# A change to a kernel

A Trainium2 kernel in raw Bass. Each change is traced through the code before it is run; then its result is given, and at the end why.

## The inputs

From the reference program:

~~~python
D_MODEL = 1024
BATCH = 1
SEQ = 512
DEPTH = 2
CHUNK = 64
N_MIXERS = 2
N_RWKV = (DEPTH + 1) // 2
N_MLSTM = DEPTH // 2
EPS = 1e-6
NEG = -1e30
RW_HEAD = 64
RW_HEADS = D_MODEL // RW_HEAD
LORA_W = 64
LORA_A = 64
LORA_G = 160
RW_SEGS = (D_MODEL, LORA_W, D_MODEL, D_MODEL, LORA_A, LORA_G)
RW_IN = sum(RW_SEGS)
GN_EPS = 64e-5
ML_HEADS = 8
ML_QK = D_MODEL // 2 // ML_HEADS
ML_V = D_MODEL // ML_HEADS
ML_QKW = 2 * ML_HEADS * ML_QK
ML_VW = ML_HEADS * ML_V
ML_IN = ML_QKW + 2 * ML_VW + 2 * ML_HEADS
CONV_W = 4
GATE_CAP = 15.0
D_FF = -(-(8 * D_MODEL) // (3 * 256)) * 256
N_RET_LAYERS = (DEPTH + 1) // 2
N_MLA_LAYERS = DEPTH // 2
ROPE_BASE = 10000.0
NORM_EPS = 1e-6
RET_HEADS = 4
RET_QK_DIM = D_MODEL // RET_HEADS
RET_V_DIM = 2 * RET_QK_DIM
RET_WIDTH = RET_HEADS * RET_V_DIM
RET_CHUNK = 128
MLA_HEADS = 16
MLA_NOPE = 128
MLA_ROPE = 64
MLA_V = 128
Q_LORA = 3 * D_MODEL // 4
KV_LORA = D_MODEL // 4
MLA_WIDTH = MLA_HEADS * MLA_V
Q_BLOCK = 128
PLE_DIM = 256
def setup_inputs(seed=0):
    out = dict(first_inputs(seed))
    for name, value in second_inputs(seed + 1).items():
        if name != "x":
            out[name + "_2"] = value
    return out
def setup_inputs(seed=0):
    import zlib
    import numpy as np
    out = dict(_drawn_inputs(seed))
    spreads = {}
    factors = {'rw_w2': 8.0,
     'rw_a0': 7.294,
     'rw_k_k': 6.302,
     'rw_k_a': 4.843,
     'rw_gn_w': 5.672,
     'rw_gn_b': 7.45,
     'ml_conv_b': 8.0,
     'ml_b_i': 23.401,
     'ml_hn_w': 4.421,
     'post_norm_g_2': 2.753,
     'ret_gn_g_2': 3.352,
     'mla_q_norm_g_2': 5.86,
     'mla_kv_norm_g_2': 3.603}
    for name, (base, spread) in spreads.items():
        noise = np.random.default_rng([zlib.crc32(name.encode()), seed]).standard_normal(out[name].shape)
        drawn = base * np.exp(spread * noise) if base else spread * noise
        out[name] = __import__('jax').numpy.asarray(drawn.astype(out[name].dtype))
    for name, factor in factors.items():
        out[name] = (out[name] * factor).astype(out[name].dtype)
    return out
~~~

## The kernel

This version passes the check below. Parts that the changes do not touch are left out, as marked.

~~~python
from contextlib import ExitStack
import numpy as np
import concourse.bass as bass
from concourse import mybir
F32 = mybir.dt.float32
F32R = mybir.dt.float32r
I32 = mybir.dt.int32
ALU = mybir.AluOpType
ACT = mybir.ActivationFunctionType
AX_X = mybir.AxisListType.X
P = 128
T = 512
D = 1024
KD = D // P
# ... lines 15 to 18 left out
SLOT = 2048
# ... lines 20 to 25 left out
MLA_HEADS, NOPE, ROPE, Q_LORA, KV_LORA, PLE = 16, 128, 64, 768, 256, 256
# ... lines 27 to 41 left out
        self.sem, self.n = sem, 0
# ... lines 43 to 60 left out
class Chip:
# ... lines 62 to 76 left out
        self.ones = self.keep("ones", [P, P])
        self.ident = self.keep("ident", [P, P])
# ... lines 79 to 86 left out
        self.bank = [ctx.enter_context(nc.psum_tensor(f"bank{n}", [P, 512], F32)) for n in range(8)]
        self.w_full = [self.sem(f"w_full{s}") for s in range(SLOTS)]
        self.pair_free = [self.sem(f"pair_free{s}") for s in range(2)]
        self.gemm_done = self.sem("gemm_done")
# ... lines 91 to 103 left out
    def tally(self, name):
        if name not in self.tallies:
            self.tallies[name] = Tally(self.sem(name))
        return self.tallies[name]
# ... lines 108 to 144 left out
    def keep_warm(self, pe, n, bank=7):
# ... lines 146 to 151 left out
    def wait_pair(self, pe, u, i=0):
        pe.wait_ge(self.pair_free[u % 2], 2 * (u // 2) + 4 * i)
    def pair(self, u):
        return self.bank[2 * (u % 2)], self.bank[2 * (u % 2) + 1]
    def wait_tile(self, eng, b, j, i=0):
        eng.wait_ge(self.gemm_done, 2 * b + j + 1 + 8 * i)
    def pe_features(self, pe, b0, u0, n, kt, rhs, before=None, split=None):
        cols = 2 * P
        def split_body(i, s):
            split.wait(pe, b0 + s, i)
            self.wait_pair(pe, u0 + s, i)
            parts = split.parts(b0 + s, kt, cols)
            for j in range(2):
                for k in range(kt):
                    if before and s == 0 and j == 0:
                        before(k)
                    mm = three(pe, self.pair(u0 + s)[j][:, :], parts, k, slice(j * P, (j + 1) * P), rhs(k),
                               k == 0, k == kt - 1)
                mm.then_inc(self.gemm_done, 1)
        if split:
            return by_four(pe, n, split_body)
        def body(i, s):
            self.wait_block(pe, b0 + s, i)
            self.wait_pair(pe, u0 + s, i)
            w = self.ring[:, (b0 + s) % SLOTS, 0:kt * cols].rearrange("p (k n) -> p k n", k=kt)
            for j in range(2):
                for k in range(kt):
                    if before and s == 0 and j == 0:
                        before(k)
                    mm = pe.matmul(self.pair(u0 + s)[j][:, :], w[:, k, j * P:(j + 1) * P], rhs(k),
                                   start=(k == 0), stop=(k == kt - 1))
                mm.then_inc(self.gemm_done, 1)
        by_four(pe, n, body)
    def pe_first(self, pe, b, u, kt, rhs, rounded, rest, split):
# ... lines 186 to 188 left out
        tiles = [(self.pair(u)[j][:, :], slice(j * P, (j + 1) * P)) for j in range(2)]
# ... lines 190 to 200 left out
    def pe_tokens(self, pe, b0, u0, n, kt, lhs, before=None, split=None, between=None):
        cols = 2 * P
        def split_body(i, s):
# ... lines 204 to 206 left out
            for j in range(2):
                for half in range(2):
                    tok = slice((2 * j + half) * P, (2 * j + half + 1) * P)
# ... lines 210 to 221 left out
        def body(i, s):
# ... lines 223 to 225 left out
            for j in range(2):
                for half in range(2):
                    for k in range(kt):
                        if before and s == 0 and j == 0 and half == 0:
                            before(k)
                        tok = (2 * j + half) * P
# ... lines 232 to 236 left out
    def pe_long(self, pe, b0, u0, tiles, halves, kt, rhs, before=None, split=None):
# ... lines 238 to 267 left out
def three(pe, out, parts, k, cols, moving, start, stop):
    (w_high, w_low), (x_high, x_low) = parts, moving
    pe.matmul(out, w_high[:, k, cols], x_high, start=start, stop=False)
    pe.matmul(out, w_high[:, k, cols], x_low, start=False, stop=False)
    return pe.matmul(out, w_low[:, k, cols], x_high, start=False, stop=stop)
class Split:
    def __init__(self, chip, b0, n, offset=None):
# ... lines 275 to 278 left out
    def high(self, act, b, i=0, cols=SLOT, behind=None):
        self.c.wait_block(act, b, i)
        if behind is not None:
            act.wait_ge(self.c.gemm_done, 2 * (behind + 1))
        elif b - self.b0 >= 2 or self.prefetched or not isinstance(i, int):
            act.wait_ge(self.c.gemm_done, 2 * (b - 1) + 8 * i)
        act.activation(self.high_buf[:, b % 2, 0:cols], self.c.ring[:, b % SLOTS, 0:cols], ACT.Copy)\
           .then_inc(self.rounded.sem, 1)
# ... lines 287 to 289 left out
    def low(self, pool, b, i=0, cols=SLOT):
        pool.wait_ge(self.rounded.sem, self.rounded.of(self.place(b)) + 4 * i)
        pool.tensor_tensor(self.c.ring_low[:, b % SLOTS, 0:cols], self.c.ring[:, b % SLOTS, 0:cols],
                           self.high_buf[:, b % 2, 0:cols].bitcast(F32), ALU.subtract).then_inc(self.rest.sem, 1)
    def wait(self, pe, b, i=0):
        pe.wait_ge(self.rest.sem, self.rest.of(self.place(b)) + 4 * i)
    def parts(self, b, kt, cols):
        return [a[:, 0:kt * cols].rearrange("p (k n) -> p k n", k=kt)
# ... lines 298 to 305 stand in the diff
        self.gain, self.shift, self.bank = gain, shift, chip.bank[bank]
        self.rstd = rstd if rstd is not None else chip.keep("rstd", [P, T])
        self.steps = {}
        own = 0 if rooted else 1
        for name, k in (("squared", own * tiles), ("mean_square", own), ("root", own), ("rstd_ready", own),
                        ("scaled", tiles if shift or high else 0), ("rounded", tiles if high else 0), ("normed", tiles)):
# ... lines 312 to 320 left out
    def square(self, act, ready=None):
        for k in range(self.tiles):
            if ready:
                ready(k)
            act.activation(self.sq(k), self.src(k), ACT.Square).then_inc(self.squared[0], 1)
    def root_and_round(self, act, each=None):
        if not self.rooted:
            act.wait_ge(self.mean_square[0], self.mean_square[1] + 1)
            act.activation(self.rstd[:, :], self.bank[:, :], ACT.Sqrt, bias=self.c.eps[:, :],
                           scale=1.0 / (self.tiles * P)).then_inc(self.root[0], 1)
# ... lines 331 to 342 left out
    def tensor(self, pe):
        for k in range(self.tiles):
            pe.wait_ge(self.squared[0], self.squared[1] + k + 1)
# ... lines 346 to 351 stand in the diff
            dve.reciprocal(self.rstd[:, :], self.rstd[:, :]).then_inc(self.rstd_ready[0], 1)
            dve.wait_ge(self.rstd_ready[0], self.rstd_ready[1] + 1)
        sem = self.scaled[0] if self.shift or self.high else self.normed[0]
        def rest(k):
            dve.wait_ge(self.rounded[0], self.rounded[1] + k + 1)
            high = self.high(k).bitcast(F32)
            if self.shift:
                dve.scalar_tensor_tensor(out=self.low(k), in0=self.dst(k), scalar=self.shift(k), in1=high,
                                         op0=ALU.add, op1=ALU.subtract).then_inc(self.normed[0], 1)
            else:
                dve.tensor_tensor(self.low(k), self.dst(k), high, ALU.subtract).then_inc(self.normed[0], 1)
# ... lines 363 to 372 left out
    def wait(self, eng, k):
        eng.wait_ge(self.normed[0], self.normed[1] + k + 1)
    def wait_high(self, eng, k):
        eng.wait_ge(self.rounded[0], self.rounded[1] + k + 1)
class Step:
    def __init__(self, chip, name, results, tally=None):
        tally = tally or chip.step_tally()
        self.name, self.sem, self.base = name, tally.sem, tally.take(results)
    def of(self, k):
        return self.base + k + 1
class Load:
    def __init__(self, chip):
        tally = chip.load_tally()
        self.sem = tally.sem
# ... lines 387 to 389 left out
        self.split, self.b0, self.norm = split, b0, norm
        split.prefetched = True
        chip.entries[chip.phase] = self
class Tail:
    def __init__(self, chip, offset, u):
        self.c, self.u, self.phase = chip, u, chip.phase
        self.sq = chip.over("tail_squares", [P, 2, T], F32, offset)
        self.acc = chip.over("tail_sum", [P, T], F32, offset + 8 * T)
        self.cols = chip.over("tail_cols", [P, T // P], F32, offset + 12 * T)
        self.root_table = chip.over("root_table", [P, 1], F32, offset + 12 * T + 32)
        self.rstd = chip.bank[5]
        self.squared, self.added = Step(chip, "tail_squared", KD), Step(chip, "tail_added", KD - 2)
        self.mean, self.root, self.inverse, self.spread = (Step(chip, "tail_" + n, 1)
                                                           for n in ("mean", "root", "inverse", "spread"))
        chip.tail = self
# ... lines 405 to 420 left out
    def add(self, dve, n):
        dve.wait_ge(self.squared.sem, self.squared.of(n))
        if n >= 2:
            dve.wait_ge(self.added.sem, self.added.of(n - 2))
        dve.tensor_tensor(self.acc[:, :], self.acc[:, :], self.sq[:, n % 2, :], ALU.add).then_inc(self.added.sem, 1)
    def tensor(self, pe):
        c, tok = self.c, lambda j: slice(j * P, (j + 1) * P)
        pe.wait_ge(self.added.sem, self.added.of(KD - 3))
        for j in range(T // P):
            pe.matmul(c.bank[4][:, j:j + 1], self.acc[:, tok(j)], c.ones[:, 0:1], start=(j == 0), stop=False)
        c.keep_warm(pe, 1)
        pe.wait_ge(self.squared.sem, self.squared.of(KD - 1))
        for j in range(T // P):
            mm = pe.matmul(c.bank[4][:, j:j + 1], self.sq[:, (KD - 1) % 2, tok(j)], c.ones[:, 0:1],
                           start=False, stop=(j == T // P - 1))
        mm.then_inc(self.mean.sem, 1)
        c.keep_warm(pe, 2)
        pe.wait_ge(self.inverse.sem, self.inverse.of(0))
        for j in range(T // P):
            mm = pe.matmul(c.bank[5][:, tok(j)], self.cols[:, j:j + 1].to_broadcast([P, P]), c.ident[:, :],
                           start=True, stop=True)
        mm.then_inc(self.spread.sem, 1)
        c.keep_warm(pe, 8)
# ... lines 444 to 469 left out
        self.split, self.b0, self.gain, self.high, self.low = split, b0, gain, high, low
        self.rounded, self.rest = (Step(chip, name, KD, chip.tally(f"{name}{chip.phase % 2}"))
                                   for name in ("entry_rounded", "entry_rest"))
        split.prefetched = True
        chip.entries[chip.phase] = self
    def parts(self, k):
        return self.high(k), self.low(k)
    def wait(self, pe, k):
        pe.wait_ge(self.rest.sem, self.rest.of(k))
# ... lines 479 to 485 left out
        self.sq = chip.over("tail_squares", [P, n, 2, T], F32, offset + 4 * n * T)
        self.squared, self.added = Step(chip, "tail_squared", n * KD), Step(chip, "tail_added", n * (KD - 2))
        self.mean = Step(chip, "tail_mean", n)
        chip.tail = self
# ... lines 490 to 492 left out
        nxt, S = self.next(), len(self.scales)
# ... lines 494 to 501 left out
        nxt, S = self.next(), len(self.scales)
# ... lines 503 to 514 left out
        S = len(self.scales)
# ... lines 516 to 521 left out
    def tensor(self, pe):
        pass
# ... lines 524 to 548 left out
MIX_ROW = {"r": 0, "w": 1, "k": 2, "v": 3, "a": 4, "g": 5}
# ... lines 550 to 560 left out
        chip.floor = chip.top
# ... lines 562 to 570 left out
def sum_heads(chip, pe, out, n, products, cols=slice(0, T)):
# ... lines 572 to 577 left out
        mm = pe.matmul(out[h * HEAD:(h + 1) * HEAD, :], chip.ident[g, col + h:col + h + 1].to_broadcast([32, HEAD]),
                       rows[g, :], start=True, stop=True)
# ... lines 580 to 598 left out
    for here, old in ((two[:, :, 0:4:3, :], f.kb), (two[:, :, 1:3, :], f.k)):
# ... lines 600 to 621 left out
def rwkv_project(chip):
    chip.limit = SBUF
# ... lines 624 to 658 left out
    b_r, b_k = chip.take_blocks(2), chip.take_blocks(4)
    b_wa, b_g, b_l, b_v = (chip.take_blocks(n) for n in (1, 1, 1, 4))
    u_r, u_k, u_wa, u_g, u_l, u_v = (chip.take_groups(n) for n in (4, 4, 1, 1, KD, 4))
    split = Split(chip, b_r, 6, offset=f.cum_offset)
# ... lines 663 to 667 left out
    squared, total_of, mean, root, inverse, spread_root = (Step(chip, "rw_norm", n) for n in (KD, KD - 1, 1, 1, 1, 1))
    unit, shift_mm, shift = Step(chip, "rw_unit", KD), Step(chip, "rw_shift_mm", 4), Step(chip, "rw_shift", 4)
    summed, scale, normed = Step(chip, "rw_summed", 8), Step(chip, "rw_scale", 4), Step(chip, "rw_normed", KD)
    part, mixed = Step(chip, "rw_part", 6 * KD), Step(chip, "rw_mixed", 6 * KD)
    x_rounded, x_rest = Step(chip, "rw_mix_rounded", 3 * KD), Step(chip, "rw_mix_rest", 3 * KD)
    first_done, low = Step(chip, "rw_first_done", 4), Step(chip, "rw_low", 2)
# ... lines 674 to 678 left out
    first, zeroed = Step(chip, "rw_first", 1), Step(chip, "rw_zeroed", 1)
# ... lines 680 to 686 left out
    def tensor(pe):
# ... lines 688 to 706 left out
        def tok(j):
            return slice(j * P, (j + 1) * P)
# ... lines 709 to 723 left out
        parts = [[a[:, n, :].rearrange("p (k n) -> p k n", k=KD) for a in (w_first_high, w_first_low)]
                 for n in range(2)]
        def first(k, n):
# ... lines 727 to 801 left out
    def scalar(act):
# ... lines 803 to 826 left out
        def mix(s, k):
            act.wait_ge(normed.sem, normed.of(k))
            row = MIX_ROW[s] * KD + k
# ... lines 830 to 921 left out
    def vector(dve):
# ... lines 923 to 942 left out
        def mix(s, k):
            row = MIX_ROW[s] * KD + k
# ... lines 945 to 1050 left out
            sp.dma_start(w_first[:, n, :], chip.io["first"][n]).then_inc(w_in[n].sem, 16)
        for i in range(4):
            chip.load(sp, b_sh + i)
            sp.dma_start(scales[i // 2][:, i % 2, :], chip.io["first"][2 + i]).then_inc(scale_in[i].sem, 16)
# ... lines 1055 to 1068 left out
    def __init__(self, chip, name, per, pairs=KD, named=False):
        self.per = per
        self.step = Step(chip, "ch_" + name, per * pairs, chip.tally("ch_" + name) if named else None)
        self.sem = self.step.sem
    def wait(self, eng, p, k=None):
        eng.wait_ge(self.sem, self.step.of(p * self.per + (self.per - 1 if k is None else k)))
def rwkv_chunks(chip):
# ... lines 1076 to 1080 left out
    chip.top = chip.x_offset
# ... lines 1082 to 1084 left out
    chip.top = low_top
# ... lines 1086 to 1097 left out
    chip.top = f.e_offset + 4 * NC_ * (2 * CHUNK + 1)
# ... lines 1099 to 1103 left out
    f.sq = chip.over("sq", [P, KD, T], F32, chip.x_offset)
# ... lines 1105 to 1108 left out
    chip.entries[chip.phase] = f
# ... lines 1110 to 1126 left out
    US = 2 * (NC_ - 1)
    gs_mm, os_mm = per("state_mm", 1, US - 2), per("state_out_mm", 1, US)
    base, grew, state = per("state_base", 1, US - 2), per("state_grew", 1, US - 2), per("state", 1, US)
    os_out, summed, late = per("state_out", 1, US - 4), per("state_summed", 1, US - 2), per("state_late", 1, 4)
    f.sq_done = per("state_square", 1, NC_ - 1)
    b_g = chip.take_blocks(1)
# ... lines 1133 to 1173 left out
    def tensor(pe):
# ... lines 1175 to 1286 left out
        def turned(n):
# ... lines 1288 to 1897 left out
    chip.limit = SBUF - 8 * SLOT
    f = chip.rwkv
    rows = chip.keep("gn_rows", [P, T])
# ... lines 1901 to 1938 left out
        parts = [[a[:, :].rearrange("p (k n) -> p k n", k=KD)
                  for a in (chip.w_high[:, (b_o + s) % 2, :], chip.ring_low[:, (b_o + s) % SLOTS, :])] for s in range(2)]
# ... lines 1941 to 1966 left out
        for n, cols in enumerate(halves):
# ... lines 1968 to 1988 left out
        for n, cols in enumerate(halves):
# ... lines 1990 to 2028 left out
    chip.floor = chip.base_floor
    return tensor, scalar, vector, gpsimd, sync
def residual(chip, dve, b0, u0, gain, tail, second_half=None):
# ... lines 2032 to 2051 left out
        self.summed, self.joined = Step(chip, "seven_summed", 4 * n), Step(chip, "seven_joined", 2 * n)
# ... lines 2053 to 2109 left out
    def low(self, dve, d, i):
        dve.wait_ge(self.summed.sem, self.summed.of(4 * d + (2 if i in (self.A11, self.S1) else 3)))
        dve.wait_ge(self.rounded.sem, self.rounded.of(7 * d + i))
        dve.tensor_tensor(self.place(d, i, 1), self.place(d, i, 0), self.high_place(d, i).bitcast(F32), ALU.subtract)\
           .then_inc(self.rest.sem, 1)
    def high(self, act, d, i):
        if i in (self.A11, self.A12):
            self.c.wait_block(act, self.blocks[d])
        elif i == self.A22:
            self.c.wait_block(act, self.blocks[d] + 1)
        else:
            n = {self.S1: 0, self.S2: 1, self.S3: 2, self.S4: 3}[i]
            act.wait_ge(self.summed.sem, self.summed.of(4 * d + n))
        if i < self.S3 and self.behind[d] is not None:
            act.wait_ge(self.c.gemm_done, 2 * (self.behind[d] + i // 2) + 2)
        elif d:
            self.wait_done(act, d - 1, i)
        act.activation(self.high_place(d, i), self.place(d, i, 0), ACT.Copy).then_inc(self.rounded.sem, 1)
# ... lines 2128 to 2148 left out
        w_high, w_low, bank = self.high_place(d, i), self.place(d, i, 1), self.bank(d, name)
# ... lines 2150 to 2161 left out
    def tensor(self, pe, d, free_a, free_d, ready):
        free_a()
        ready(self.A11)
        self.product(pe, d, self.A11, "a", True)
        free_d()
        ready(self.S1)
        self.product(pe, d, self.S1, "d", True)
        pe.wait_ge(self.seeded.sem, self.seeded.of(3 * d))
        ready(self.S2)
        self.product(pe, d, self.S2, "b", False)
        ready(self.A12)
        self.product(pe, d, self.A12, "a", False)
        pe.wait_ge(self.seeded.sem, self.seeded.of(3 * d + 2))
        ready(self.S3)
        self.product(pe, d, self.S3, "c", False)
        ready(self.S4)
        self.product(pe, d, self.S4, "b", False)
        pe.wait_ge(self.joined.sem, self.joined.of(2 * d))
        ready(self.A22)
        self.product(pe, d, self.A22, "c", False)
# ... lines 2182 to 2225 left out
    def high(self, act, n):
        act.wait_ge(self.made.sem, self.made.of(n))
        if n == 3:
            self.freed(act)
        act.activation(self.x(n, "high"), self.x(n, "raw"), ACT.Copy).then_inc(self.rounded.sem, 1)
    def low(self, dve, n):
        dve.wait_ge(self.rounded.sem, self.rounded.of(n))
        if n < 2:
            dve.wait_ge(self.made.sem, self.made.of(2 * n + 1))
        if n == 3:
            self.freed(dve)
        dve.tensor_tensor(self.x(n, "low"), self.x(n, "raw"), self.x(n, "high").bitcast(F32), ALU.subtract)\
           .then_inc(self.rest.sem, 1)
# ... lines 2239 to 2267 left out
    first = Split(chip, b0, 2)
# ... lines 2269 to 2289 left out
    rows = [(chip.io["gains"][layer, 1, n // 4][:, n % 4, :], m + 40 + n) for n in range(KD)]
# ... lines 2291 to 2293 left out
    here = [chip.tally(f"ada_here{s}") for s in range(2)]
# ... lines 2295 to 2316 left out
        def parts(k):
            return h_high[:, k, :], h_low[:, k, :]
# ... lines 2319 to 2358 left out
        def high(d, half):
            act.wait_ge(product.sem, product.of(2 + 2 * d + half))
            act.activation(hidden_place(hid_high, d, half), product_of(half), ACT.Copy).then_inc(rounded.sem, 1)
# ... lines 2362 to 2460 left out
        def low(d, half):
            dve.wait_ge(rounded.sem, rounded.of(2 + 2 * d + half))
            dve.tensor_tensor(hidden_place(hid_low, d, half), product_of(half),
                              hidden_place(hid_high, d, half).bitcast(F32), ALU.subtract).then_inc(rest.sem, 1)
# ... lines 2465 to 2604 left out
def mlstm(chip):
    m = 48
    H = ML_HEADS
    ST = T // P
# ... lines 2609 to 2627 left out
    cols = chip.keep("token_cols", [P, 7, ST, 1])
    rows = chip.keep("gate_rows", [40, 5, T])
# ... lines 2630 to 2635 left out
    rows = range(ADA_EARLY, 40)
    here = [chip.tally(f"ada_here{s}") for s in range(2)]
# ... lines 2638 to 2644 left out
    b_g, u_g = chip.take_blocks(1), chip.take_groups(1)
# ... lines 2646 to 2648 left out
    split = Split(chip, b_qk, 17)
# ... lines 2650 to 2658 left out
    sq, den, power, factor = Step(chip, "ml_sq", ST * H), Step(chip, "ml_den", 5 * H), Step(chip, "ml_pow", 2 * H), \
        Step(chip, "ml_factor", H)
    scaled, t_mm = Step(chip, "ml_scaled", ST * H), Step(chip, "ml_t_mm", H)
    half, og_ready = Step(chip, "ml_half", 2), Step(chip, "ml_og", H)
    z_mul, z_rounded, z_ready = Step(chip, "ml_z_product", H), Step(chip, "ml_z_rounded", H), Step(chip, "ml_z", H)
# ... lines 2664 to 2676 left out
    def tensor(pe):
        def parts(k):
            return h_high[:, k, :], h_low[:, k, :]
# ... lines 2680 to 2725 left out
        def turn(hd):
# ... lines 2727 to 2776 left out
        for hd in range(H):
# ... lines 2778 to 2873 left out
        for hd in range(H):
# ... lines 2875 to 2944 left out
        for hd in range(H):
# ... lines 2946 to 2987 left out
        for hd in range(H):
# ... lines 2989 to 3038 left out
        for hd in range(H):
# ... lines 3040 to 3072 left out
    def __init__(self, chip, column, tables_first=False):
        self.chip, self.column = chip, column
# ... lines 3075 to 3116 left out
    def wait(self, eng):
        eng.wait_ge(self.ready.sem, self.ready.of(0))
class Post:
    def __init__(self, chip, y, split, b0, u0):
        self.y, self.split, self.b0, self.u0 = y, split, b0, u0
        chip.post, self.chip, self.phase = self, chip, chip.phase
    def next(self):
        return self.chip.entries[self.phase + 1]
def retention(chip):
    ST, RH = T // P, RET_HEADS
    VT = RET_V // P
    WIDE = [T - i * P for i in range(ST)]
# ... lines 3129 to 3146 left out
    turn = chip.keep("turned", [P, 4, T])
    sq = chip.over("o_squared", [P, VT, T], F32, turn_offset)
# ... lines 3149 to 3151 left out
    before = chip.tail
    b_g, u_g = chip.take_blocks(8), chip.take_groups(8)
    heads = [(chip.take_blocks(4), chip.take_groups(4)) for _ in range(RH)]
    b_o, u_o = chip.take_blocks(8), chip.take_groups(4)
    split = Split(chip, b_g, b_o + 8 - b_g)
    entry = RawEntry(chip, split, b_g, lambda n: chip.fold[:, n:n + 1], lambda n: h_high[:, n, :],
                     lambda n: h_low[:, n, :])
    both, roots, inverse = Step(chip, "ret_both", 1), Step(chip, "ret_in_root", 2), Step(chip, "ret_inverse", 2)
# ... lines 3160 to 3163 left out
    turned = Step(chip, "ret_turned", 4 * 8)
# ... lines 3165 to 3170 left out
    summed = Step(chip, "ret_summed", (VT - 1) * RH)
    root, recip = Step(chip, "ret_root", RH), Step(chip, "ret_rstd", RH)
    spread, rstd_ready = Step(chip, "ret_spread", RH), Step(chip, "ret_rstd_row", RH)
    scaled, z_ready = Step(chip, "ret_scaled", RH * VT), Step(chip, "ret_z", RH * VT)
    z_rounded, z_rest = Step(chip, "ret_z_rounded", RH * VT), Step(chip, "ret_z_rest", RH * VT)
    post = Post(chip, y, split, b_o, u_o)
    def tok(j):
        return slice(j * P, (j + 1) * P)
    def later(i):
        return slice(AT[i], AT[i] + WIDE[i])
    def tensor(pe):
        h_parts = entry.parts
# ... lines 3183 to 3215 left out
        def mean_square(hd):
# ... lines 3217 to 3236 left out
        for hd, (b, u) in enumerate(heads):
# ... lines 3238 to 3328 left out
        for hd, (b, u) in enumerate(heads):
# ... lines 3330 to 3446 left out
        def finish(hd, each=None):
# ... lines 3448 to 3463 left out
        for hd in range(RH):
# ... lines 3465 to 3487 left out
        self.split, self.b_p, self.u_p, self.b_g = split, b_p, u_p, b_g
        self.x_high, self.x_low, self.pp = x_high, x_low, pp
        self.p_in = chip.over("ple_in", [P, 2, T], F32, base)
        self.sq = chip.over("y_squares", [P, 2, T], F32, base + 8 * T)
# ... lines 3492 to 3503 left out
    def tensor(self, pe):
        chip = self.c
        pe.wait_ge(self.loaded.sem, self.loaded.landed)
        chip.wait_block(pe, self.b_p)
        w = chip.ring[:, self.b_p % SLOTS, :].rearrange("p (k n) -> p k n", k=2)
        for n in range(KD):
            u = self.u_p + n // 2
            if n % 2 == 0:
                chip.wait_pair(pe, u)
            for k in range(2):
                mm = pe.matmul(chip.pair(u)[n % 2][:, :], w[:, k, n * P:(n + 1) * P], self.p_in[:, k, :],
                               start=(k == 0), stop=(k == 1))
            mm.then_inc(self.proj.sem, 1)
            if n == 0:
                pe.wait_ge(self.added.sem, self.added.of(KD - 3))
                pe.matmul(chip.bank[4][:, :], chip.ones[:, :], self.acc[:, :], start=True, stop=False)
                pe.wait_ge(self.squared.sem, self.squared.of(KD - 1))
                pe.matmul(chip.bank[4][:, :], chip.ones[:, :], self.sq[:, (KD - 1) % 2, :], start=False, stop=True)\
                  .then_inc(self.mean.sem, 1)
        pe.wait_ge(self.proj.sem, self.proj.of(KD - 1))
        pe.sem_inc(chip.gemm_done, 2)
# ... lines 3525 to 3575 left out
        def add(k):
            dve.wait_ge(self.scaled.sem, self.scaled.of(k))
            dve.tensor_tensor(x[:, k, :], x[:, k, :], y[:, k, :], ALU.add).then_inc(self.x_ready.sem, 1)
        def low(k):
            dve.wait_ge(self.rounded.sem, self.rounded.of(k))
            dve.tensor_tensor(self.x_low[:, k, :], x[:, k, :], self.x_high[:, k, :].bitcast(F32), ALU.subtract)\
               .then_inc(self.rest.sem, 1)
# ... lines 3583 to 3592 left out
    def wait(self, pe, k):
        pe.wait_ge(self.rest.sem, self.rest.of(k))
    def wait_high(self, pe, k):
        pe.wait_ge(self.rounded.sem, self.rounded.of(k))
def ple(chip, layer):
# ... lines 3598 to 3608 left out
    prod, added = Step(chip, "ple_product", KD), Step(chip, "ple_added", KD)
# ... lines 3610 to 3613 left out
    def tensor(pe):
        def parts(k):
            return x_high[:, k, :], x_low[:, k, :]
        chip.pe_first(pe, b_g, u_g, KD, parts, lambda k: entry.wait_high(pe, k), lambda k: entry.wait(pe, k), split)
        chip.pe_features(pe, b_g + 1, u_g + 1, 3, KD, parts, split=split)
# ... lines 3619 to 3650 left out
def mla(chip):
    ST, H = T // P, MLA_HEADS
    SCALE = float(NOPE + ROPE) ** -0.5
    QT, CT = Q_LORA // P, KV_LORA // P
    h_offset = chip.top
    WIDE = [T - i * P for i in range(ST)]
# ... lines 3657 to 3660 left out
    c, c_high = chip.keep("latents", [P, QT + CT, T]), chip.keep("latents_high", [P, QT + CT, T], F32R)
    c_low = chip.over("latents_low", [P, QT + CT, T], F32R, c_offset)
# ... lines 3663 to 3665 left out
    kr_raw = chip.over("k_rope", [P, T], F32, chip.top)
    kr_low = chip.keep("k_rope_low", [P, T], F32R)
    first_turn = chip.over("turned_first", [P, 4, T], F32, chip.top)
# ... lines 3669 to 3671 left out
    scaled_trig = chip.over("scaled_trig", [P, 2, T], F32, v_offset)
# ... lines 3673 to 3681 left out
    turn = chip.over("turned", [P, 4, T], F32, work)
    turn_high = chip.over("turned_high", [P, 4, T], F32R, work)
    pr = chip.over("probs", [P, sum(WIDE)], F32, work)
    pt = chip.over("probs_t", [P, sum(WIDE)], F32, work + 4 * sum(WIDE))
    k_offset = work + 8 * sum(WIDE)
    kn_high, kn_low = (chip.over("k_nope_" + n, [P, 4, T], F32R, k_offset + 16 * T * i)
                       for i, n in enumerate(("high", "low")))
    assert k_offset + 32 * T <= chip.limit
# ... lines 3690 to 3699 stand in the diff
    quarters = [(chip.take_blocks(4), chip.take_groups(7)) for _ in range(4)]
    b_o, u_o = chip.take_blocks(8), chip.take_groups(4)
    split = Split(chip, b_c, b_o + 8 - b_c)
    entry = RawEntry(chip, split, b_c, lambda n: chip.v("pre_g")[:, KD + n:KD + n + 1], lambda n: h_high[:, n, :],
                     lambda n: h_low[:, n, :])
# ... lines 3705 to 3712 stand in the diff
    up_mm = Step(chip, "mla_up_mm", 4 * 7)
    s_mm = Step(chip, "mla_scores", H * ST)
    masked, top = (Step(chip, "mla_" + n, H * ST) for n in ("masked", "max"))
    ex, inv, soft = (Step(chip, "mla_" + n, H * ST) for n in ("exp", "inverse", "softmax"))
    t_mm, t_copy = Step(chip, "mla_t_mm", H * ST), Step(chip, "mla_t_copy", H * ST)
    o_mm = Step(chip, "mla_o_mm", H)
    silu, z_ready = Step(chip, "mla_silu", H), Step(chip, "mla_z", H)
    z_rounded, z_rest = Step(chip, "mla_z_rounded", H), Step(chip, "mla_z_rest", H)
    post = Post(chip, y, split, b_o, u_o)
    def latent_parts(n):
        return c_high[:, n, :], c_low[:, n, :]
    def tok(j):
# ... lines 3725 to 3730 stand in the diff
    def tensor(pe):
        h_parts = entry.parts
# ... lines 3733 to 3742 stand in the diff
        for qt in range(4):
            b, u = quarters[qt]
            if qt and u % 2:
                pe.wait_ge(z_ready.sem, z_ready.of(4 * qt - 1))
            chip.pe_features(pe, b, u, 1, QT, latent_parts, split=split)
            if qt and u % 2 == 0:
                pe.wait_ge(z_ready.sem, z_ready.of(4 * qt - 1))
# ... lines 3750 to 3752 left out
            def up_tile(n):
# ... lines 3754 to 3766 left out
                else:
                    mm.then_inc(chip.gemm_done, 2)
            def scores(hd):
                a = hd % 4
                for j in range(ST):
# ... lines 3772 to 3774 left out
                    pe.matmul(out, qn_high[:, a, tok(j)], kn_high[:, a, keys], start=True, stop=False)
                    pe.matmul(out, qn_high[:, a, tok(j)], kn_low[:, a, keys], start=False, stop=False)
                    pe.matmul(out, qn_low[:, a, tok(j)], kn_high[:, a, keys], start=False, stop=False)
# ... lines 3778 to 3796 stand in the diff
            for n in range(6):
                up_tile(n)
            pe.wait_ge(raised.sem, raised.of(12 * qt + 7))
            pe.wait_ge(q_rope_high.sem, q_rope_high.of(8 * qt + 7))
            pe.wait_ge(q_rope_low.sem, q_rope_low.of(8 * qt + 7))
            pe.wait_ge(k_rope.sem, k_rope.of(0))
            pe.wait_ge(raised_rest.sem, raised_rest.of(8 * qt + 7))
# ... lines 3804 to 3806 left out
            for a in range(4):
                if a < 3:
                    scores(4 * qt + a + 1)
                if a == 0:
                    pe.wait_ge(raised.sem, raised.of(12 * qt + 11))
                values(4 * qt + a)
        pe.wait_ge(z_ready.sem, z_ready.of(H - 1))
        for r in range(4):
            for tile in range(2):
# ... lines 3816 to 3824 left out
                mm.then_inc(chip.gemm_done, 2)
        post.next().tensor(pe)
    def scalar(act):
        rope.load(act)
        act.wait_ge(before.mean.sem, before.mean.of(0))
        act.activation(rho[:, :], chip.bank[4][:, :], ACT.Sqrt, bias=chip.eps[:, :], scale=1.0 / D)\
           .then_inc(in_root.sem, 1)
# ... lines 3832 to 3843 stand in the diff
                split.high(act, b_g + n // 2 + 2, cols=SLOT if n < H - 4 else QT * 2 * P)
            act.wait_ge(gated.sem, gated.of(n))
# ... lines 3846 to 3848 left out
        q_norm.root_and_round(act, each=lambda k: gate(8 + k))
# ... lines 3850 to 3852 left out
        def round_z(n):
            act.wait_ge(z_ready.sem, z_ready.of(n))
            act.activation(z_high[:, n, :], z[:, n, :], ACT.Copy).then_inc(z_rounded.sem, 1)
        for qt in range(4):
            b, u = quarters[qt]
            split.high(act, b + 2, cols=QT * 2 * P)
            for m in range(2):
                act.wait_ge(q_raw.sem, q_raw.of(2 * qt + m))
                act.activation(turn_high[:, 2 * m + 1, :], turn[:, 2 * m, :], ACT.Copy).then_inc(q_rounded.sem, 1)
# ... lines 3862 to 3888 left out
            for a in range(4):
                hd = 4 * qt + a
                for j in range(ST):
                    n = hd * ST + j
                    act.wait_ge(top.sem, top.of(n))
                    if hd:
                        act.wait_ge(t_mm.sem, t_mm.of(hd * ST - 1))
# ... lines 3896 to 3900 left out
                if a == 0:
                    raise_tile(6)
                    raise_tile(7)
                    split.high(act, b + 5, cols=QT * 2 * P if qt < 3 else SLOT)
# ... lines 3905 to 3916 stand in the diff
        post.next().scalar(act)
    def vector(dve):
# ... lines 3919 to 3921 left out
        for n in range(QT + CT):
            u = u_c + n // 2
            chip.wait_tile(dve, b_c + n // 2, n % 2)
# ... lines 3925 to 3931 left out
            if n == 4:
                for j, f in enumerate((rope.cos, rope.sin)):
                    dve.tensor_tensor(scaled_trig[:, j, :], f[:, :], rho[:, :], ALU.mult).then_inc(trig.sem, 1)
                dve.wait_ge(trig.sem, trig.of(1))
                for f in (rope.cos, rope.sin):
                    dve.tensor_scalar(f[:, :], f[:, :], SCALE, None, ALU.mult).then_inc(trig.sem, 1)
# ... lines 3938 to 3953 stand in the diff
            dve.tensor_tensor(z[:, n, :], chip.pair(u)[n % 2][:, :], rho[:, :], ALU.mult).then_inc(gated.sem, 1)
            dve.wait_ge(gated.sem, gated.of(n))
            dve.sem_inc(chip.pair_free[u % 2], 1)
        def rest_of_z(first, last):
            for n in range(first, last):
                dve.wait_ge(z_rounded.sem, z_rounded.of(n))
                dve.tensor_tensor(z_low[:, n, :], z[:, n, :], z_high[:, n, :].bitcast(F32), ALU.subtract)\
# ... lines 3961 to 3966 stand in the diff
        gate(15)
        for qt in range(4):
            b, u = quarters[qt]
            chip.wait_tile(dve, b, 1)
            if qt == 0:
                dve.wait_ge(k_rounded.sem, k_rounded.of(0))
                dve.tensor_tensor(kr_low[:, :], kr_raw[:, :], kr_high[:, :].bitcast(F32), ALU.subtract)\
                   .then_inc(k_rope.sem, 1)
                kv_norm.wait(dve, CT - 1)
# ... lines 3976 to 3982 stand in the diff
                   .then_inc(q_raw.sem, 1)
            def rest(n):
                g = u + 1 + n // 2
                dve.wait_ge(raised.sem, raised.of(12 * qt + n))
# ... lines 3987 to 3990 left out
                else:
                    dve.tensor_tensor(kn_low[:, n - 4, :], chip.pair(g)[n % 2][:, :],
                                      kn_high[:, n - 4, :].bitcast(F32), ALU.subtract).then_inc(raised_rest.sem, 1)
                dve.wait_ge(raised_rest.sem, raised_rest.of(8 * qt + n))
                dve.sem_inc(chip.pair_free[g % 2], 1)
            def rope_low(half, g):
                rows = slice(32 * g, 32 * g + 32)
                dve.wait_ge(q_rounded.sem, q_rounded.of(2 * qt + half))
# ... lines 3999 to 4024 left out
            def normalise(hd):
                for j in range(ST):
# ... lines 4027 to 4033 left out
                    dve.tensor_scalar(pr[:, row(j)], pr[:, row(j)], s1, None, ALU.mult).then_inc(soft.sem, 1)
            def gate_head(hd):
                dve.wait_ge(o_mm.sem, o_mm.of(hd))
                dve.tensor_tensor(z[:, hd, :], z[:, hd, :], chip.bank[2 + hd % 2][:, :], ALU.mult)\
                   .then_inc(z_ready.sem, 1)
            for a in range(4):
                maxima(4 * qt + a)
                normalise(4 * qt + a)
                if a:
                    gate_head(4 * qt + a - 1)
            dve.wait_ge(split.rest.sem, split.rest.of(split.place(b + 4)))
            split.low(dve, b + 5, cols=QT * 2 * P if qt < 3 else SLOT)
            gate_head(4 * qt + 3)
        rest_of_z(0, H)
# ... lines 4048 to 4054 stand in the diff
            b = quarters[qt][0]
            if qt:
                pool.wait_ge(split.rest.sem, split.rest.of(split.place(b + 1)))
            split.low(pool, b + 2, cols=QT * 2 * P)
            split.low(pool, b + 3)
            split.low(pool, b + 4, cols=QT * 2 * P if qt < 3 else SLOT)
# ... lines 4061 to 4065 left out
def block_trunk(nc, io, phases):
    with ExitStack() as ctx:
# ... lines 4068 to 4071 left out
        for phase in phases:
            chip.begin_phase()
            first = chip.blocks
# ... lines 4075 to 4135 left out
def tiles(a):
    return np.ascontiguousarray(np.asarray(a).reshape(-1, P).T)
def weight_blocks(w, kt, cols):
    n = w.shape[1] // cols
    b = w.reshape(kt, P, n, cols).transpose(2, 1, 0, 3).reshape(n, P, kt * cols)
    return slotted(b)
# ... lines 4142 to 4165 left out
def stream_ffn(i, layer):
# ... lines 4167 to 4171 left out
    row = 0
# ... lines 4173 to 4184 left out
def stream_retention(i):
# ... lines 4186 to 4190 left out
    return [g, *heads, weight_blocks(out, 2 * KD, P)]
def stream_ple(i, layer):
    proj = i["ple_w_proj_2"][layer].reshape(2, P, D).transpose(1, 0, 2).reshape(1, P, SLOT)
    return [proj, weight_blocks(i["ple_w_gate_2"][layer], KD, 2 * P)]
def stream_mla(i):
# ... lines 4196 to 4203 stand in the diff
    for n in range(0, MLA_HEADS, 4):
        halves = [uq[:, n:n + 4, NOPE + 32 * a:NOPE + 32 * a + 32].reshape(Q_LORA, P) for a in range(2)]
        out.append(weight_blocks(np.concatenate(halves, 1), 6, 2 * P))
        out.append(weight_blocks(uq[:, n:n + 4, :NOPE].reshape(Q_LORA, 4 * P), 6, 2 * P))
# ... lines 4208 to 4291 left out
~~~

## The check

Each version is built for the chip and then run in the instruction-level simulator with its race detector on. The run must end, and the outputs must be finite and agree with the reference within bounds. A version can fail by a data race, a semaphore race, a deadlock, NaN or inf, wrong values, a read of memory that it has not written, or a refusal by the build. The simulator fills memory that was never written with NaN and refuses most reads of bytes that still belong to an earlier tile.

## Change 1, to the kernel above

~~~diff
--- before.py
+++ after.py
@@ -298,8 +298,10 @@
                 for a in (self.high_buf[:, b % 2, :], self.c.ring_low[:, b % SLOTS, :])]
 class Norm:
     def __init__(self, chip, src, dst, tiles, gain, shift=None, bank=4, rstd=None, squares=None,
-                 high=None, low=None, rooted=False):
+                 high=None, low=None, rooted=False, summed=False):
         self.rooted = rooted
+        if summed:
+            self.added = Step(chip, "norm_added", tiles - 1, chip.tally("norm_added"))
         self.high, self.low = high, low
         self.sq = squares or dst
         self.c, self.src, self.dst, self.tiles = chip, src, dst, tiles
@@ -346,6 +348,15 @@
             mm = pe.matmul(self.bank[:, :], self.c.ones[:, :], self.sq(k),
                            start=(k == 0), stop=(k == self.tiles - 1))
         mm.then_inc(self.mean_square[0], 1)
+    def add(self, dve, k):
+        dve.wait_ge(self.squared[0], self.squared[1] + k + 1)
+        if k > 1:
+            dve.wait_ge(self.added.sem, self.added.of(k - 2))
+        dve.tensor_tensor(self.sq(0), self.sq(0), self.sq(k), ALU.add).then_inc(self.added.sem, 1)
+    def tensor_summed(self, pe):
+        pe.wait_ge(self.added.sem, self.added.of(self.tiles - 2))
+        pe.matmul(self.bank[:, :], self.c.ones[:, :], self.sq(0), start=True, stop=True)\
+          .then_inc(self.mean_square[0], 1)
     def vector(self, dve, each=None):
         if not self.rooted:
             dve.wait_ge(self.root[0], self.root[1] + 1)
@@ -3690,10 +3701,10 @@
     before = chip.tail
     q_norm = Norm(chip, lambda n: c[:, n, :], lambda n: c[:, n, :], QT,
                   lambda n: chip.v("q_g")[:, n:n + 1], squares=lambda n: c_sq[:, n, :], rstd=rstd,
-                  high=lambda n: c_high[:, n, :], low=lambda n: c_low[:, n, :])
+                  high=lambda n: c_high[:, n, :], low=lambda n: c_low[:, n, :], summed=True)
     kv_norm = Norm(chip, lambda n: c[:, QT + n, :], lambda n: c[:, QT + n, :], CT,
                    lambda n: chip.v("kv_g")[:, n:n + 1], squares=lambda n: c_sq[:, QT + n, :], rstd=rope.ang,
-                   bank=5, high=lambda n: c_high[:, QT + n, :], low=lambda n: c_low[:, QT + n, :])
+                   bank=5, high=lambda n: c_high[:, QT + n, :], low=lambda n: c_low[:, QT + n, :], summed=True)
     b_c, u_c = chip.take_blocks(4), chip.take_groups(4)
     b_r, u_r = chip.take_blocks(1), chip.take_groups(1)
     b_g, u_g = chip.take_blocks(8), chip.take_groups(8)
@@ -3705,8 +3716,8 @@
     in_root, inverse, trig = Step(chip, "mla_in_root", 1), Step(chip, "mla_in_inverse", 1), Step(chip, "mla_trig", 4)
     gated = Step(chip, "mla_gated", H)
     lat = Step(chip, "mla_latent", QT + CT)
-    k_raw, k_rounded, k_rope = Step(chip, "mla_k_raw", 4), Step(chip, "mla_k_rounded", 1), Step(chip, "mla_k_rope", 1)
-    turned = Step(chip, "mla_turned", 4 * 5)
+    k_raw, k_rounded, k_rope = Step(chip, "mla_k_raw", 1), Step(chip, "mla_k_rounded", 1), Step(chip, "mla_k_rope", 1)
+    turned = Step(chip, "mla_turned", 5 + 4 * 4)
     q_raw, q_rounded = Step(chip, "mla_q_raw", 2 * 4), Step(chip, "mla_q_rounded", 2 * 4)
     q_rope_high, q_rope_low = Step(chip, "mla_q_rope_high", 8 * 4), Step(chip, "mla_q_rope_low", 8 * 4)
     raised, raised_rest = Step(chip, "mla_raised", 4 * 12), Step(chip, "mla_raised_rest", 4 * 8)
@@ -3725,6 +3736,10 @@
         return slice(j * P, (j + 1) * P)
     def later(i):
         return slice(AT[i], AT[i] + WIDE[i])
+    TURNS = (0, 1, 3, 2)
+    def turned_place(hd, i):
+        bank, first = {0: (0, 0), 1: (1, P), 2: (2 + (hd + 1) % 2, 0), 3: (1, 0)}[i]
+        return chip.bank[bank][:, first:first + WIDE[i]]
     def row(j, first=0, last=None):
         at_ = P * (j * (j + 1) // 2)
         return slice(at_ + first * P, at_ + (j + 1 if last is None else last) * P)
@@ -3733,10 +3748,15 @@
         chip.pe_first(pe, b_c, u_c, KD, h_parts, lambda n: entry.wait_high(pe, n), lambda n: entry.wait(pe, n), split)
         before.sums(pe, 4)
         chip.pe_features(pe, b_c + 1, u_c + 1, 3, KD, h_parts, split=split)
-        chip.pe_features(pe, b_r, u_r, 1, KD, h_parts, split=split)
+        split.wait(pe, b_r)
+        chip.wait_pair(pe, u_r)
+        parts = split.parts(b_r, KD, P)
+        for k in range(KD):
+            mm = three(pe, chip.pair(u_r)[0][:, :], parts, k, slice(0, P), h_parts(k), k == 0, k == KD - 1)
+        mm.then_inc(chip.gemm_done, 2)
         chip.pe_features(pe, b_g, u_g, 4, KD, h_parts, split=split)
-        q_norm.tensor(pe)
-        kv_norm.tensor(pe)
+        q_norm.tensor_summed(pe)
+        kv_norm.tensor_summed(pe)
         chip.pe_features(pe, b_g + 4, u_g + 4, 4, KD, h_parts, split=split)
         q_norm.wait(pe, QT - 1)
         kv_norm.wait(pe, CT - 1)
@@ -3778,19 +3798,17 @@
                     pe.matmul(out, qr[:, a, tok(j)], kr_high[:, keys], start=False, stop=False)
                     pe.matmul(out, qr[:, a, tok(j)], kr_low[:, keys], start=False, stop=True).then_inc(s_mm.sem, 1)
             def values(hd):
-                for i in range(ST):
-                    n = hd * ST + i
-                    if n >= 2:
-                        pe.wait_ge(t_copy.sem, t_copy.of(n - 2))
+                for i in TURNS:
+                    out = turned_place(hd, i)
+                    if i == 2 and hd:
+                        pe.wait_ge(z_ready.sem, z_ready.of(hd - 1))
                     for j in range(i, ST):
                         if i == 0:
                             pe.wait_ge(soft.sem, soft.of(hd * ST + j))
-                        mm = pe.transpose(chip.bank[i % 2][:, tok(j)], pr[:, row(j, i, i + 1)], chip.ident[:, :])
+                        mm = pe.transpose(out[:, tok(j - i)], pr[:, row(j, i, i + 1)], chip.ident[:, :])
                     mm.then_inc(t_mm.sem, 1)
-                if hd >= 2:
-                    pe.wait_ge(z_ready.sem, z_ready.of(hd - 2))
                 for i in range(ST):
-                    pe.wait_ge(t_copy.sem, t_copy.of(hd * ST + i))
+                    pe.wait_ge(t_copy.sem, t_copy.of(hd * ST + TURNS.index(i)))
                     mm = pe.matmul(chip.bank[2 + hd % 2][:, i * P:T], v[:, i, (hd % 4) * P:(hd % 4 + 1) * P],
                                    pt[:, later(i)], start=(i == 0), stop=(i == ST - 1))
                 mm.then_inc(o_mm.sem, 1)
@@ -3832,12 +3850,12 @@
         split.high(act, b_c + 2)
         split.high(act, b_c + 3)
         rope.scalar(act)
-        for n in range(2, 4):
-            split.high(act, b_c + n + 2)
+        split.high(act, b_r, cols=KD * P)
+        split.high(act, b_g)
         q_norm.square(act, ready=lambda n: act.wait_ge(lat.sem, lat.of(n)))
         kv_norm.square(act, ready=lambda n: act.wait_ge(lat.sem, lat.of(QT + n)))
         split.high(act, b_g + 1)
-        act.wait_ge(k_raw.sem, k_raw.of(3))
+        act.wait_ge(k_raw.sem, k_raw.of(0))
         act.activation(kr_high[:, :], kr_raw[:, :], ACT.Copy).then_inc(k_rounded.sem, 1)
         def gate(n):
             if n % 2:
@@ -3905,12 +3923,11 @@
                 if qt == 3 and a >= 2:
                     round_z(2 * a - 4)
                     round_z(2 * a - 3)
-                for i in range(ST):
-                    n = hd * ST + i
-                    act.wait_ge(t_mm.sem, t_mm.of(n))
+                for i in TURNS:
+                    act.wait_ge(t_mm.sem, t_mm.of(hd * ST + TURNS.index(3 if i == 1 else i)))
                     if hd:
                         act.wait_ge(o_mm.sem, o_mm.of(hd - 1))
-                    act.activation(pt[:, later(i)], chip.bank[i % 2][:, i * P:T], ACT.Copy)\
+                    act.activation(pt[:, later(i)], turned_place(hd, i), ACT.Copy)\
                        .then_inc(t_copy.sem, 1)
         for n in range(4, H):
             round_z(n)
@@ -3938,16 +3955,18 @@
         def turn_pair(n, out, x1, x2, cos=rope.cos[:, :], sin=rope.sin[:, :]):
             for m, (a, b) in enumerate(((x1, cos), (x2, sin), (x2, cos), (x1, sin))):
                 dve.tensor_tensor(out[:, m, :], a[:, :], b, ALU.mult).then_inc(turned.sem, 1)
-            dve.wait_ge(turned.sem, turned.of(4 * n + 3))
+            dve.wait_ge(turned.sem, turned.of(5 + 4 * n + 3))
         chip.wait_tile(dve, b_r, 1)
         dve.wait_ge(trig.sem, trig.of(3))
-        turn_pair(0, first_turn, *chip.pair(u_r), scaled_trig[:, 0, :], scaled_trig[:, 1, :])
+        x = chip.pair(u_r)[0]
+        dve.tensor_tensor(first_turn[:, 0, :], x[:, :], scaled_trig[:, 0, :], ALU.mult).then_inc(turned.sem, 1)
+        for g in range(4):
+            here, there = (slice(32 * a, 32 * a + 32) for a in (g, g ^ 1))
+            dve.scalar_tensor_tensor(out=first_turn[there, 1, :], in0=x[here, :], scalar=-1.0 if g % 2 else 1.0,
+                                     in1=scaled_trig[here, 1, :], op0=ALU.mult, op1=ALU.mult).then_inc(turned.sem, 1)
+        dve.wait_ge(turned.sem, turned.of(4))
         dve.sem_inc(chip.pair_free[u_r % 2], 2)
-        for g in range(4):
-            rows = slice(32 * g, 32 * g + 32)
-            a = 2 * (g % 2)
-            dve.tensor_tensor(kr_raw[rows, :], first_turn[rows, a, :], first_turn[rows, a + 1, :],
-                              ALU.add if g % 2 else ALU.subtract).then_inc(k_raw.sem, 1)
+        dve.tensor_tensor(kr_raw[:, :], first_turn[:, 0, :], first_turn[:, 1, :], ALU.add).then_inc(k_raw.sem, 1)
         def gate(n):
             u = u_g + n // 2
             chip.wait_tile(dve, b_g + n // 2, n % 2)
@@ -3961,6 +3980,10 @@
                    .then_inc(z_rest.sem, 1)
         for n in range(8):
             gate(n)
+            if 1 <= n < QT:
+                q_norm.add(dve, n)
+            elif n == QT:
+                kv_norm.add(dve, 1)
         q_norm.vector(dve, each=lambda k: gate(8 + k))
         kv_norm.vector(dve)
         gate(14)
@@ -3976,7 +3999,7 @@
                 dve.wait_ge(gated.sem, gated.of(H - 1))
             else:
                 dve.wait_ge(o_mm.sem, o_mm.of(4 * qt - 1))
-            turn_pair(qt + 1, turn, *chip.pair(u))
+            turn_pair(qt, turn, *chip.pair(u))
             dve.sem_inc(chip.pair_free[u % 2], 2)
             for half, op in enumerate((ALU.subtract, ALU.add)):
                 dve.tensor_tensor(turn[:, 2 * half, :], turn[:, 2 * half, :], turn[:, 2 * half + 1, :], op)\
@@ -4048,7 +4071,7 @@
         post.next().vector(dve)
     def gpsimd(pool):
         for b in range(b_c + 2, quarters[0][0]):
-            split.low(pool, b)
+            split.low(pool, b, cols=KD * P if b == b_r else SLOT)
         for n in range(2):
             split.low(pool, quarters[0][0] + n, cols=QT * 2 * P)
         for qt in range(4):
@@ -4196,8 +4219,8 @@
     w = i["mla_w_in_2"][0]
     c = Q_LORA + KV_LORA
     r1, r2 = w[:, c:c + 32], w[:, c + 32:c + 64]
-    rope_w = np.concatenate([r1] * 4 + [r2] * 4, 1)
-    out = [weight_blocks(w[:, :c], KD, 2 * P), weight_blocks(rope_w, KD, 2 * P),
+    rope_w = np.concatenate([r1, r2] * 2, 1)
+    out = [weight_blocks(w[:, :c], KD, 2 * P), weight_blocks(rope_w, KD, P),
            weight_blocks(w[:, c + ROPE:], KD, 2 * P)]
     uq = i["mla_w_uq_2"][0].reshape(Q_LORA, MLA_HEADS, NOPE + ROPE)
     uk, uv = i["mla_w_uk_2"][0], i["mla_w_uv_2"][0]
~~~

### Trace

1. The hunks in order.
- `Norm(summed=True)`: new step `added` on tally `norm_added`.
- `add`, `tensor_summed`: VectorE sums squares into `sq(0)`; one matmul into bank 4 or 5.
- Both MLA norms set `summed`.
- `k_raw` 4 to 1; `turned` 20 to 21.
- `TURNS`, `turned_place`: banks 0 to 3.
- Rope gemm: one tile, 128 columns, `gemm_done` +2.
- `values`: new order and places; the `t_copy.of(n - 2)` and `z_ready.of(hd - 2)` waits go.
- ScalarE: `split.high(b_r, cols=1024)`, `k_raw.of(0)`, copies from `turned_place`.
- VectorE: new rope-key rotation, `add` calls, `turn_pair(qt)`.
- GpSimd: `cols` for `b_r`.
- Host: `[r1, r2] * 2`, block of 8 × 128.

2. `norm_added` counts. QT = 768/128 = 6, CT = 2. `q_norm` takes 5 results at base B, `kv_norm` takes 1 at B+5. VectorE runs `q_norm.add` for n = 1..5, reaching B+1..B+5, then `kv_norm.add(dve, 1)`, reaching B+6. Add k waits `added.of(k - 2)` = B+k-1, which is the previous add, so the in-place chain is ordered. `tensor_summed` waits `of(4)` = B+5 and, for kv, `of(0)` = B+6. One engine increments, and the counts meet.

3. Squares are read only after they are written. `add(k)` waits `squared[1] + k + 1`; the count comes from ScalarE alone and covers tiles 0..k. A cycle? The squares come before `split.high(act, b_g + 1)` on ScalarE and need only `lat`, which VectorE raises in the loop printed ahead of `gate(0)`. TensorE reaches `tensor_summed` after blocks b_g..b_g+3, whose tiles feed gates 0..7, and the last add follows gate 6. No instruction waits on a later one. Both inputs of `add` start at partition 0. The `c_sq` dtype and placement are left out.

4. The rope block. `kt * cols` = 8 × 128 = 1024 on the host, in `high`, in `low` and in `split.parts(b_r, KD, P)`, so nothing past column 1024 is read. The old loop rounded b_c+4 = b_r and b_c+5 = b_g, the same two blocks as now. `gemm_done` still gains 2 for the block, and `wait_tile(dve, b_r, 1)` asks 2·b_r+2, which is met. `pair_free` still gains 2, after `turned.of(4)`, the last read of the bank.

5. Rotation values. Quadrants of x hold r1, r2, r1, r2. For g = 0, `first_turn[32:64, 1]` = r1·sin; for g = 1, `first_turn[0:32, 1]` = −r2·sin; g = 2 and 3 repeat this on 64..127. The add gives r1·cos − r2·sin in even quadrants and r2·cos + r1·sin in odd ones. The old code subtracted planes 0, 1 for even g and added planes 2, 3 for odd g, with the same results. All 128 partitions of plane 1 are written before the add, which follows `turned.of(4)`. `in0` is PSUM and `in1` the only SBUF input, and both start at `here`. The Trainium skill, "VectorE: DVE Perf Modes", states that the back end compares the start partitions of the SBUF inputs, and a single SBUF input cannot differ. The output is a 32-partition slice at a quadrant start.

6. `turned` totals: 5 first, then `turn_pair(qt)` waits `of(5 + 4n + 3)` = base+9 at qt = 0 and base+21 at qt = 3, matching 5 + 16. `k_raw` has one increment and one wait.

7. Places. WIDE = 512, 384, 256, 128. i=0 takes bank 0 [0:512], i=1 bank 1 [128:512], i=3 bank 1 [0:128], i=2 bank 2+(hd+1)%2 [0:256]. `tok(j - i)` fills each exactly. `t_mm` order is 0, 1, 3, 2. ScalarE waits index 0 for i=0, index 2 for i=1 and i=3, and index 3 for i=2, so bank 1 is read only once both groups have landed. `t_copy` order is also 0, 1, 3, 2, and the matmul for i waits `TURNS.index(i)`: 0, 1, 3, 2 for i = 0..3. These agree. The groups i=1, 2, 3 follow i=0, which has waited `soft` for j = 0..3.

8. Banks 0 and 1 without `t_copy.of(n - 2)`. Do the transposes of head hd overwrite what ScalarE still copies for hd−1? TensorE has passed `t_copy.of((hd-1)*4 + 3)` before the i=2 matmul of `values(hd - 1)`, which is the last copy of that head. That wait closes it. At a quarter's first head, banks 0 and 1 are also a gemm pair. They were read by VectorE before `raised_rest.of(8 * qt + 7)` and by ScalarE before `raised.of(12 * qt + 11)`, and TensorE waits both before `values(4 * qt)`.

9. The i=2 place: hd = 0 gives bank 3, hd = 1 bank 2, hd = 15 bank 2. That bank held the output of hd−1, read by `gate_head(hd - 1)`, and `z_ready.of(hd - 1)` covers the read. For hd = 0 the waits of step 8 cover bank 3 as a gemm pair. Next, `values(hd + 1)` accumulates in this bank, 2+(hd+1)%2, after the copy of i=2 of hd, again by the `t_copy` wait of step 8. Its first matmul has `start=True` over [0:512], so the transposed data is overwritten.

10. The removed `z_ready.of(hd - 2)`. The output bank of hd was read by `gate_head(hd - 2)`. The wait `z_ready.of(hd - 1)` comes earlier in the same call, and VectorE raises `z_ready` in head order, so the old wait is implied.

11. Collisions in banks 2 and 3. During `values(hd)` TensorE accumulates in 2+hd%2 while ScalarE reads the other bank. `gate_head(hd)` reads 2+hd%2 after `o_mm.of(hd)`, and the next write there is the i=2 transposes of hd+1, behind `z_ready.of(hd)`. ScalarE reads it after `t_mm` of those. At quarter ends the `z_ready.of(4 * qt - 1)` waits protect the pair.

12. Deadlock from `z_ready.of(hd - 1)`? For a ≥ 1 VectorE runs `maxima(hd)`, `normalise(hd)`, then `gate_head(hd - 1)`, which needs `o_mm(hd - 1)`, issued earlier on TensorE. `normalise(hd)` needs the exps of hd, which wait `t_mm.of(hd * ST - 1)`, the last transposes of hd−1, also issued earlier. For a = 0, `gate_head(4 * qt - 1)` ran in the previous quarter. The same `t_mm` wait still guards `pr`, since index 3 remains the last group. The chain `scores(hd + 1)` before `values(hd)` is unchanged; the score banks are left out.

13. Weighing. Counts agree for `norm_added`, `turned`, `k_raw`, `t_mm`, `t_copy` and `gemm_done`. No printed line yields a race, a cycle or an unwritten read. The riskiest new access is the i=2 transpose into bank 2+(hd+1)%2, closed by `pe.wait_ge(z_ready.sem, z_ready.of(hd - 1))`, and its reuse by the `t_copy` wait of step 8. Smaller doubts are the quadrant-shifted output of `scalar_tensor_tensor` and the extra semaphore. The forecast is a pass.

Verdict before the run: it passes the check (chance of passing: 77 in 100).

### Result

The version passed the check. It also gave the right result on a Trainium2 chip.

## Why change 1 passed

A near version failed with a data race:

~~~text
PsumBankConflict: PSUM bank conflict (core 0): DVE READ(bank5) and the earlier PE WRITE(bank5) both use PSUM bank 5, partitions 0-31, and nothing orders them: the earlier instruction is PE instruction #11892 and engine DVE is only synchronized with PE instructions through #11873.
Prior Instruction I-14120 :  PE Matmult out=[dt.float32@bank5_set+384:[[512, 128], [1, 128]]] in=[dt.float32@ident_5_53_set:[[128, 128], [1, 128]], dt.float32@probs_203_251_set+1024:[[1280, 128], [1, 128]]] start_tensor_calc=True stop_tensor_calc=True is_transpose=True tile_size=(128, 128) tile_position=(0, 0)  update:S[step26]++1
[cut]
~~~

From that version to this one (the hunks that bear on the fault; one other is left out):

~~~diff
--- before.py
+++ after.py
@@ -3737,6 +3737,7 @@
     def later(i):
         return slice(AT[i], AT[i] + WIDE[i])
-    def turned_place(i):
-        bank, first = ((0, 0), (1, P), (5, 2 * P), (1, 0))[i]
+    TURNS = (0, 1, 3, 2)
+    def turned_place(hd, i):
+        bank, first = {0: (0, 0), 1: (1, P), 2: (2 + (hd + 1) % 2, 0), 3: (1, 0)}[i]
         return chip.bank[bank][:, first:first + WIDE[i]]
     def row(j, first=0, last=None):
@@ -3798,6 +3799,8 @@
                     pe.matmul(out, qr[:, a, tok(j)], kr_low[:, keys], start=False, stop=True).then_inc(s_mm.sem, 1)
             def values(hd):
-                for i in range(ST):
-                    out = turned_place(i)
+                for i in TURNS:
+                    out = turned_place(hd, i)
+                    if i == 2 and hd:
+                        pe.wait_ge(z_ready.sem, z_ready.of(hd - 1))
                     for j in range(i, ST):
                         if i == 0:
@@ -3923,10 +3924,9 @@
                     round_z(2 * a - 4)
                     round_z(2 * a - 3)
-                for i in range(ST):
-                    n = hd * ST + i
-                    act.wait_ge(t_mm.sem, t_mm.of(n))
+                for i in TURNS:
+                    act.wait_ge(t_mm.sem, t_mm.of(hd * ST + TURNS.index(3 if i == 1 else i)))
                     if hd:
                         act.wait_ge(o_mm.sem, o_mm.of(hd - 1))
-                    act.activation(pt[:, later(i)], turned_place(i), ACT.Copy)\
+                    act.activation(pt[:, later(i)], turned_place(hd, i), ACT.Copy)\
                        .then_inc(t_copy.sem, 1)
         for n in range(4, H):
~~~

The easiest place to break was the PSUM home of the i=2 transposes. The near version put them at `(5, 2 * P)`. The message's prior instruction is that write: output at `bank5_set+384` is column 256 + `tok(1)`, and input `+1024` is `row(3, 2, 3)` = 768 + 256, so i=2, j=3. VectorE read bank 5 with no wait reaching it. That read is cut from the message; it is likely a read of scores in the left-out `maxima`, since `scores(hd + 1)` is issued before `values(hd)`.

The rule comes from the message and from the Trainium skill, "PSUM — Partial Sum Buffer": two engines must be kept apart per bank and quadrant, even on disjoint columns, and on a chip a collision raises an error and corrupts reads.

This version moves the group to bank `2 + (hd + 1) % 2`, the output bank of head hd−1. Its printed VectorE reader in the head loop is `gate_head(hd - 1)`, and `pe.wait_ge(z_ready.sem, z_ready.of(hd - 1))` puts the write after it. `TURNS` issues that group last. Bank 1 holds both i=1 and i=3, so ScalarE's copy of i=1 waits `TURNS.index(3)`; the near version waited only for i=1's own group, a likely second conflict, which the message shown does not report.

The trace in hindsight. Steps 7, 9 and 11 decided it: they checked each transposed group by bank and named `z_ready.of(hd - 1)` and the bank 1 wait. Steps 8 and 9 rested on left-out lines (`raise_tile`, part of `rest`) for the claim that the `raised` and `raised_rest` waits cover banks 0, 1 and 3 at a quarter's first head. Step 3 lacked the `c_sq` declaration and step 12 the score banks, both stated. The build, the simulator pass and the right result on the chip settle the two doubts of step 13: the quadrant-shifted output of `scalar_tensor_tensor` and the extra semaphore.

To carry over. When a change moves a TensorE output to another PSUM bank, or packs two groups into one bank, list every other engine's access to that whole bank, not only to those columns, and find the wait that separates each from the new write.
